# Hybrid layer: chunked window attention plus gated recurrence, prefill and decode

A Trainium2 kernel in Tile, and a series of changes to it. Each change is traced through the code, then its result is given.

The kernel walks three superblocks of tokens, each in two blocks, and for every superblock it runs four recurrence heads (`proj_g`, `proc_g`) and four attention head pairs (`proj_a`, `proc_a`). `x_steps` normalizes rows of `x`, transposes them on the Tensor engine and stores them as a high part `xh` and a residual `xl`, and `project` multiplies both by split weights into PSUM and hands each block to an evacuation function. Mixed outputs go by DMA to the `mixd` tensors in DRAM, and `out_phase` reads them back, multiplies by `w_out`, adds the input and normalizes. SBUF is divided into the pools `cst`, `wk`, `pa`, `px` and `pg`, with `pw` taking the place of `pg` near the end. Dependencies between tiles are tracked, and a slot passes to the next tile of its tag when all accessors of the earlier tile are done.

## The inputs

The reference program's inputs, by name, type and shape:

~~~text
x_prompt: float32 [1, 2048, 1024]
x_sample: float32 [1, 64, 1024]
cache_attn_k: float32 [1, 1, 512, 8, 64]
cache_attn_v: float32 [1, 1, 512, 8, 64]
state_hgrn: float32 [1, 1, 4, 128, 128]
ln_in_g: float32 [1, 1024]
w_in: float32 [1, 1024, 4096]
rel_bias: float32 [1, 8, 257]
lb_gamma: float32 [2, 512]
hg_norm_g: float32 [1, 4, 128]
w_out: float32 [1, 1024, 1024]
ln_f_g: float32 [1024]
~~~

## The kernel

This version passes the check below.

~~~python
from contextlib import ExitStack
import concourse.bass as bass
import concourse.tile as tile
from concourse import mybir
from concourse.masks import make_identity
from concourse._compat import with_exitstack
F32 = mybir.dt.float32
F32R = mybir.dt.float32r
U32 = mybir.dt.uint32
AF = mybir.ActivationFunctionType
ALU = mybir.AluOpType
PSUM = bass.MemoryType.PSUM
DRAM = bass.MemoryType.DRAM
P = 128
D = 1024
KT = D // P
SEQ = 2048
DEC = 64
WIN = 512
NPAIR = 4
NHB = 4
EPS = 1e-6
WBUFS = 2
RAWB = 2
XNB = 3
ACCB = 2
TRB = 2
BIG = 1e30
XTAG = [["tr", "tr"], ["s", "acc"], ["s", "acc"]]
WARM = [14, 4, 4]
FIRST_TAGS = ["tr", "s", "tr"]
FIRST_POOL = [0, 0, 0]
SUPER = [
    (0, 768, [(0, 384), (384, 384)]),
    (768, 768, [(0, 384), (384, 384)]),
    (1536, 576, [(0, 256), (256, 320)]),
]
@with_exitstack
def hymba_step(
    ctx: ExitStack,
    tc: tile.TileContext,
    x_prompt,
    x_sample,
    cache_k,
    cache_v,
    state_in,
    ln_in_g,
    w_in,
    rel_rev,
    lb_gamma,
    hg_norm_g,
    w_out,
    ln_f_g,
    y_prompt,
    y_sample,
    nk_prompt,
    nv_prompt,
    ns_prompt,
    nk_sample,
    nv_sample,
    ns_sample,
):
    nc = tc.nc
    act = nc.scalar
    dve = nc.vector
    pool = nc.gpsimd
    pe = nc.tensor
    sp = nc.sync
    act.preload_act_table_set("natural_log_exp_and_others")
    cst = ctx.enter_context(tc.tile_pool(name="cst", bufs=1))
    wk = ctx.enter_context(tc.tile_pool(name="wk", bufs=2))
    dr = ctx.enter_context(tc.tile_pool(name="dr", bufs=1, space=DRAM))
    ps = ctx.enter_context(tc.tile_pool(name="ps", bufs=2, space=PSUM))
    uid = [0]
    def T(pool_, shape, dt, tag, **kw):
        uid[0] += 1
        return pool_.tile(list(shape), dt, tag=tag, name=f"{tag}_{uid[0]}", **kw)
    def psum(tag, shape=(P, 512), bufs=None):
        return T(ps, shape, F32, tag, bufs=bufs)
    def acc_ps():
        return psum("acc", bufs=ACCB)
    def s_ps():
        return psum("s", (P, 2, 512), bufs=1)
    def tr_ps():
        return psum("tr", bufs=TRB)
    def pv_ps():
        return psum("pv", bufs=1)
    def f32(ap):
        return ap.bitcast(F32)
    ident = T(cst, [P, P], F32, "ident")
    make_identity(nc, ident)
    flip = T(cst, [P, P], F32, "flip")
    ones = T(cst, [P, P], F32R, "ones")
    mask = T(cst, [P, P], U32, "mask")
    eps_t = T(cst, [P, 1], F32, "eps")
    pool.memset(eps_t, EPS)
    one_t = T(cst, [P, 1], F32, "one")
    pool.memset(one_t, 1.0)
    reset = T(cst, [P, 384], F32, "reset")
    zeros = T(cst, [P, DEC], F32, "zeros")
    asb = [T(cst, [P, P], F32, f"asb{i}") for i in range(3)]
    g_norm = T(cst, [P, NHB], F32, "gnorm")
    lb = T(cst, [P, NHB], F32, "lb")
    oml = T(cst, [P, NHB], F32, "oml")
    st_p = [T(cst, [P, P], F32, f"stp{h}") for h in range(NHB)]
    st_s = T(cst, [P, NHB, P], F32, "sts")
    def late_constants():
        maskf = asb[0]
        pool.memset(maskf, 1.0)
        dve.tensor_copy(ones, maskf)
        pool.affine_select(out=maskf, in_=maskf, pattern=[[1, P]], compare_op=ALU.is_ge, fill=0.0,
                           base=0, channel_multiplier=-1)
        dve.tensor_copy(mask, maskf)
        pool.memset(flip, 1.0)
        pool.affine_select(out=flip, in_=flip, pattern=[[1, P]], compare_op=ALU.is_equal, fill=0.0,
                           base=-(P - 1), channel_multiplier=1)
        pool.memset(zeros, 0.0)
        pool.memset(reset, 1.0)
        pool.memset(reset.rearrange("p (b t) -> p b t", t=32)[:, :, 0:1], 0.0)
        for a in asb:
            pool.memset(a, 0.0)
        sp.dma_start(g_norm, hg_norm_g)
        lbg = T(cst, [P, 2, NHB], F32, "lbg")
        sp.dma_start(lbg, lb_gamma)
        lmx = T(cst, [P, NHB], F32, "lmx")
        le = T(cst, [P, 2, NHB], F32, "le")
        dve.tensor_tensor(lmx, lbg[:, 0], lbg[:, 1], ALU.max)
        for i in range(2):
            dve.tensor_sub(le[:, i], lbg[:, i], lmx)
        act.activation(le, le, AF.Exp)
        dve.tensor_add(lmx, le[:, 0], le[:, 1])
        dve.reciprocal(lmx, lmx)
        dve.tensor_mul(lb, le[:, 0], lmx)
        dve.tensor_scalar(oml, lb, -1.0, 1.0, ALU.mult, ALU.add)
        sp.dma_start(st_s, state_in.rearrange("h k v -> k h v"))
    mixd = [T(dr, [8, P, n], F32, f"mixd{i}") for i, (_, n, _) in enumerate(SUPER)]
    carry = [[T(dr, [P, 5, 512], F32, f"carry{s}_{p}") for p in range(NPAIR)] for s in range(2)]
    biasd = [T(dr, [P, 2, 640], F32, f"biasd{p}") for p in range(NPAIR)]
    def load_bias(sb, p):
        nb = T(wk, [P, 2, 640], F32, "bias", bufs=1)
        if sb:
            sp.dma_start(nb, biasd[p])
            return nb
        win = T(wk, [P, 4, P], F32, "ck", bufs=1).rearrange("p (h a) c -> p h (a c)", h=2)
        sp.dma_start(win, bass.AP(rel_rev.tensor, 2 * p * 383, [[1, P], [383, 2], [1, 256]]))
        far = T(wk, [P, 2], F32, "far", bufs=1)
        sp.dma_start(far, bass.AP(rel_rev.tensor, 2 * p * 383, [[0, P], [383, 2]]))
        pw = acc_ps()
        pe.matmul(pw, flip, win.rearrange("p h c -> p (h c)"), start=True, stop=True)
        for h in range(2):
            dve.tensor_scalar(nb[:, h, 0:384], reset, 0.0, far[:, h : h + 1], ALU.mult, ALU.subtract)
        dve.tensor_scalar(nb[:, :, 384:640], pw.rearrange("p (h c) -> p h c", h=2), -1.0, None, ALU.mult)
        dve.memset(nb[64:128, :, 0:64], BIG)
        dve.memset(nb[0:64, :, 576:640], BIG)
        sp.dma_start(biasd[p], nb)
        return nb
    pa = ctx.enter_context(tc.tile_pool(name="pa", bufs=1))
    px = ctx.enter_context(tc.tile_pool(name="px", bufs=1))
    stkG = ExitStack()
    pg = stkG.enter_context(tc.tile_pool(name="pg", bufs=1, side="right"))
    g_in = T(px, [P, D], F32, "gin")
    def load_gain(g):
        sp.dma_start(g_in, g.rearrange("(o d) -> o d", o=1).broadcast_to([P, D]))
    def rstd_of(ss, rows, n):
        r = T(wk, [P, 1], F32, "rstd", bufs=4)
        act.activation(r[:rows], ss[:rows], AF.Ln, bias=eps_t[:rows], scale=1.0 / n)
        act.activation(r[:rows], r[:rows], AF.Exp, scale=-0.5)
        return r
    def x_rows(tok, rows):
        if tok < SEQ:
            return x_prompt[tok : tok + rows, :]
        return x_sample[tok - SEQ : tok - SEQ + rows, :]
    def x_steps(sb, i, xt):
        t0, n, blocks = SUPER[sb]
        off, bn = blocks[i]
        xs = []
        def step(c):
            if not xs:
                xs.append(T(px, [P, KT, 384], F32R, "xh", bufs=2))
                xs.append(T(px, [P, KT, 384], F32R, "xl", bufs=2))
                xt.append((xs[0], xs[1], off, bn))
            xh, xl = xs
            rows = min(P, bn - c)
            xn = T(px, [P, D], F32, "xn", bufs=XNB)
            sp.dma_start(xn[:rows], x_rows(t0 + off + c, rows))
            if t0 + off + c == 0:
                load_gain(ln_in_g)
            junk = T(px, [P, D], mybir.dt.bfloat16, "junk", bufs=1)
            ss = T(wk, [P, 1], F32, "ss", bufs=4)
            act.activation(junk[:rows], xn[:rows], AF.Square, accum_out=ss[:rows])
            r = rstd_of(ss, rows, D)
            eng = pool if t0 + off == 0 and FIRST_POOL[c // P] else dve
            eng.scalar_tensor_tensor(xn[:rows], xn[:rows], r[:rows], g_in[:rows], ALU.mult, ALU.mult)
            tag = XTAG[sb][i]
            first = t0 + off == 0
            if first:
                tag = FIRST_TAGS[c // P]
            if tag == "s":
                ptiles = [(0, 8, s_ps().rearrange("p h c -> p (h c)"))]
            else:
                ptiles = [(k0, k0 + 4, None) for k0 in (0, 4)]
            for k0, k1, pt in ptiles:
                if pt is None:
                    pt = acc_ps() if tag == "acc" else psum(tag, bufs={"g": 1, "tr": TRB, "pv": 1}[tag])
                for kt in range(k0, k1):
                    pe.transpose(pt[:, (kt - k0) * P : (kt - k0) * P + rows], xn[:rows, kt * P : (kt + 1) * P],
                                 ident[:rows, :rows])
                src = pt.rearrange("p (j t) -> p j t", t=P)[:, :, :rows]
                dh = xh[:, k0:k1, c : c + rows]
                dl = xl[:, k0:k1, c : c + rows]
                act.copy(dh, src)
                dve.tensor_sub(dl, src, f32(dh))
        return [lambda c=c: step(c) for c in range(0, bn, P)]
    def load_w(nt):
        wh = T(px, [P, KT, P], F32R, "wh", bufs=WBUFS)
        wl = T(px, [P, KT, P], F32R, "wl", bufs=WBUFS)
        raw = T(px, [P, KT, P], F32, "wraw", bufs=RAWB)
        sp.dma_start(raw, w_in[nt].rearrange("p (k n) -> p k n", k=KT))
        act.copy(wh, raw)
        pool.tensor_sub(wl, raw, f32(wh))
        return wh, wl
    def project(nt, xt, evac):
        wh, wl = load_w(nt)
        for xh, xl, off, bn in xt:
            acc = acc_ps()
            for kt in range(KT):
                for i, (w, x) in enumerate(((wh, xh), (wh, xl), (wl, xh))):
                    pe.matmul(acc[:, :bn], w[:, kt, :], x[:, kt, :bn],
                              start=(kt == 0 and i == 0), stop=(kt == KT - 1 and i == 2))
            evac(acc[:, :bn], off, bn)
            if between:
                between.pop(0)()
    between = []
    def parts(xt, split):
        if split is None:
            yield xt
            return
        for i, steps in enumerate(split):
            between.extend(steps)
            yield [xt[i]]
            while between:
                between.pop(0)()
    def sigmoid(dst, src, bn):
        act.activation(dst, src, AF.Exp, scale=-1.0)
        act.activation(dst, dst, AF.Ln, bias=one_t)
        act.activation(dst, dst, AF.Exp, scale=-1.0)
    def split_k(src, kd, kl, c0, n):
        act.copy(kd[0:64, 0, c0 : c0 + n], src[0:64])
        act.copy(kd[64:128, 1, c0 : c0 + n], src[64:128])
        dve.tensor_sub(kl[0:64, c0 : c0 + n], src[0:64], f32(kd[0:64, 0, c0 : c0 + n]))
        dve.tensor_sub(kl[64:128, c0 : c0 + n], src[64:128], f32(kd[64:128, 1, c0 : c0 + n]))
        dve.tensor_copy(kd[64:128, 0, c0 : c0 + n], kd[0:64, 0, c0 : c0 + n])
        dve.tensor_copy(kd[0:64, 1, c0 : c0 + n], kd[64:128, 1, c0 : c0 + n])
    def split_v(src, v, t0, nt, rows):
        s4 = src.rearrange("p t (h d) -> p t h d", h=2)
        dh = v[:rows, t0 : t0 + nt, 0::3, :]
        act.copy(dh, s4)
        dve.tensor_sub(v[:rows, t0 : t0 + nt, 1:3, :], s4, f32(dh))
    def proj_a(sb, p, xt, split=None):
        t0, n, _ = SUPER[sb]
        q = T(pa, [P, 2, 768], F32R, "q", bufs=2)
        kd = T(pa, [P, 2, 1280], F32R, "kd")
        kl = T(pa, [P, 1280], F32R, "kl")
        v = T(pa, [P, 10, 4, 64], F32R, "v")
        sg = T(pa, [P, 768], F32, "sga", bufs=2)
        last = sb == len(SUPER) - 1
        if sb:
            cd = carry[sb - 1][p]
            sp.dma_start(f32(kd[:, :, 0:512]), cd[:, 0:2, :])
            sp.dma_start(f32(kl[:, 0:512]), cd[:, 2, :])
            sp.dma_start(f32(v[:, 0:4].rearrange("p t s d -> p (t s d)")),
                         cd[:, 3:5, :].rearrange("p a c -> p (a c)"))
        def ev_q(acc, off, bn):
            c = slice(off, off + bn)
            act.activation(q[0:64, 0, c], acc[0:64], AF.Copy, scale=-0.125)
            act.activation(q[64:128, 1, c], acc[64:128], AF.Copy, scale=-0.125)
            dve.scalar_tensor_tensor(q[64:128, 0, c], acc[0:64], -0.125, f32(q[0:64, 0, c]),
                                     ALU.mult, ALU.subtract)
            dve.scalar_tensor_tensor(q[0:64, 1, c], acc[64:128], -0.125, f32(q[64:128, 1, c]),
                                     ALU.mult, ALU.subtract)
        def ev_k(acc, off, bn):
            split_k(acc, kd, kl, 512 + off, bn)
            if last:
                kn = T(wk, [P, 384], F32, "vT", bufs=2)
                act.copy(kn[:, :bn], acc)
                to_rows(kn, off, bn, nk_prompt, nk_sample, None)
        def to_rows(src, off, bn, out_p, out_s, v_):
            pt = acc_ps()
            nt = (bn + P - 1) // P
            full = bn // P
            for j in range(nt):
                r = min(P, bn - j * P)
                pe.transpose(pt[:r, j * P : (j + 1) * P], src[:, j * P : j * P + r], ident)
            for a, b, rows in ((0, full, P), (full, nt, bn - full * P)):
                if b <= a:
                    continue
                s3 = pt[:rows, a * P : b * P].rearrange("p (t d) -> p t d", d=P)
                if v_ is not None:
                    split_v(s3, v_, 4 + off // P + a, b - a, rows)
                if out_p is not None:
                    st = T(wk, [P, 384], F32, "sig", bufs=2).rearrange("p (t d) -> p t d", d=P)
                    dve.tensor_copy(st[:rows, : b - a], s3)
                    row = off + a * P
                    if row < WIN:
                        sp.dma_start(
                            out_p[row : row + (b - a) * P, p * P : (p + 1) * P].rearrange("(t q) d -> q t d", q=P),
                            st[:, : b - a])
                    else:
                        sp.dma_start(out_s[:, p * P : (p + 1) * P], st[:rows, 0])
        def ev_v(acc, off, bn):
            vt = T(wk, [P, 384], F32, "vT", bufs=2)
            act.copy(vt[:, :bn], acc)
            to_rows(vt, off, bn, nv_prompt if last else None, nv_sample if last else None, v)
        def ev_g(acc, off, bn):
            sig = T(wk, [P, 384], F32, "sig", bufs=2)
            sigmoid(sig[:, :bn], acc, bn)
            dve.tensor_mul(sg[:, off : off + bn], sig[:, :bn], acc)
        bias = load_bias(sb, p)
        for part in parts(xt, split):
            project(12 + p, part, ev_g)
            project(0 + p, part, ev_q)
            project(4 + p, part, ev_k)
            project(8 + p, part, ev_v)
        if not last:
            cd = carry[sb][p]
            sp.dma_start(cd[:, 0:2, :], f32(kd[:, :, n : n + 512]))
            sp.dma_start(cd[:, 2, :], f32(kl[:, n : n + 512]))
            sp.dma_start(cd[:, 3:5, :].rearrange("p a c -> p (a c)"),
                         f32(v[:, n // P : n // P + 4].rearrange("p t s d -> p (t s d)")))
        return q, kd, kl, v, sg, bias
    def softmax_rows(h, q, kd, kl, bias, qc, rows, spans, bcol, nk):
        sps = s_ps()
        hs = slice(0, 64) if h == 0 else slice(64, 128)
        for i, (k0, kn) in enumerate(spans):
            pe.matmul(sps[:rows, i, :kn], q[:, h, qc : qc + rows], kd[:, h, k0 : k0 + kn], start=True, stop=False)
        for i, (k0, kn) in enumerate(spans):
            pe.matmul(sps[:rows, i, :kn], q[hs, h, qc : qc + rows], kl[hs, k0 : k0 + kn], start=False, stop=True)
        s = T(wk, [P, 640], F32, "s", bufs=2)
        nm = T(wk, [P, 2], F32, "nm", bufs=4)
        if len(spans) == 1 or spans[0][1] == spans[1][1]:
            ns, kn = len(spans), spans[0][1]
            dve.tensor_tensor_reduce(
                s[:rows, :nk].rearrange("p (a c) -> p a c", a=ns), sps[:rows, :ns, :kn],
                bias[:rows, h, bcol : bcol + nk].rearrange("p (a c) -> p a c", a=ns),
                1.0, 3e38, ALU.add, ALU.min, nm[:rows, 0:1])
        else:
            c0 = 0
            for i, (k0, kn) in enumerate(spans):
                dve.tensor_tensor_reduce(s[:rows, c0 : c0 + kn], sps[:rows, i, :kn],
                                         bias[:rows, h, bcol + c0 : bcol + c0 + kn],
                                         1.0, 3e38, ALU.add, ALU.min, nm[:rows, i : i + 1])
                c0 += kn
            dve.tensor_tensor(nm[:rows, 0:1], nm[:rows, 0:1], nm[:rows, 1:2], ALU.min)
        return softmax_exp(s, nm, rows, nk)
    def softmax_exp(s, nm, rows, nk):
        sm = T(wk, [P, 1], F32, "sm", bufs=4)
        pr = T(wk, [P, 640], F32, "pr", bufs=2)
        act.activation(pr[:rows, :nk], s[:rows, :nk], AF.Exp, bias=nm[:rows, 0:1], scale=-1.0,
                       accum_out=sm[:rows])
        dve.reciprocal(sm[:rows], sm[:rows])
        pool.tensor_tensor(pr[:rows, :nk], pr[:rows, :nk], sm[:rows].to_broadcast([rows, nk]), ALU.mult)
        return pr
    def finish_pv(h, pv, ol, qn):
        hs, ls = (slice(0, 64), slice(64, 128)) if h == 0 else (slice(64, 128), slice(0, 64))
        act.copy(ol[hs, :qn], pv[ls, 0, :qn])
        for i in range(2):
            dve.tensor_add(ol[hs, :qn], ol[hs, :qn], pv[hs, i, :qn])
    def split_p(pt, pieces):
        ph = T(wk, [P, 2, 512], F32R, "ph", bufs=2)
        for kr, a, b in pieces:
            act.copy(ph[:kr, 0, a:b], pt[:kr, a:b])
            dve.tensor_sub(ph[:kr, 1, a:b], pt[:kr, a:b], f32(ph[:kr, 0, a:b]))
        return ph
    def vcols(v, t, h, rows):
        return v[:rows, t, 2 * h : 2 * h + 2, :].rearrange("p s d -> p (s d)")
    def pv_group(h, v, items, qn):
        pv = pv_ps().rearrange("p (s q) -> p s q", s=2)
        groups, cur, used = [], [], 0
        for it in items:
            w = sum(x[2] for x in it[2])
            if used + w > 512:
                groups.append(cur)
                cur, used = [], 0
            cur.append((it, used))
            used += w
        groups.append(cur)
        k = 0
        for g in groups:
            pt = tr_ps()
            wid = 0
            krows = g[0][0][1]
            for it, off in g:
                t, kr, qs = it
                o = off
                for pr, c, rows, qo in qs:
                    pe.transpose(pt[:kr, o : o + rows], pr[:rows, c : c + kr], ident[:rows, :rows])
                    o += rows
                wid = o
            ph = split_p(pt, [(krows, 0, wid)])
            for it, off in g:
                t, kr, qs = it
                w = sum(x[2] for x in qs)
                q0 = qs[0][3]
                pe.matmul(pv[:, :, q0 : q0 + w], vcols(v, t, h, kr), ph[:kr, :, off : off + w],
                          start=(k == 0), stop=(k == len(items) - 1))
                k += 1
        return pv
    def proc_a(sb, p, data):
        q, kd, kl, v, sg, bias = data
        t0, n, _ = SUPER[sb]
        npr = min(n, SEQ - t0)
        for g0 in range(0, npr, 256):
            mix = T(wk, [P, 256], F32, "mixa", bufs=2)
            for h in range(2):
                prs = []
                for b in range(2):
                    blk = (t0 + g0) // P + b
                    nk = min(5, blk + 1) * P
                    qc = g0 + b * P
                    kend = 512 + qc + P
                    k0 = kend - nk
                    if nk == 640:
                        spans = [(k0, 320), (k0 + 320, 320)]
                    else:
                        spans = [(k0, nk)]
                    prs.append((softmax_rows(h, q, kd, kl, bias, qc, P, spans, 640 - nk, nk), nk))
                b0 = (t0 + g0) // P
                kt_lo = max(0, b0 - 4)
                items = []
                def piece(kt, b):
                    pr, nk = prs[b]
                    first = b0 + b + 1 - nk // P
                    return (pr, (kt - first) * P, P, b * P)
                base = t0 // P - 4
                full = [kt for kt in range(max(0, b0 - 3), b0 + 1)]
                for kt in full:
                    items.append((kt - base, P, [piece(kt, 0), piece(kt, 1)]))
                if b0 - 4 >= 0:
                    items.append((b0 - 4 - base, P, [piece(b0 - 4, 0)]))
                items.append((b0 + 1 - base, P, [piece(b0 + 1, 1)]))
                pv = pv_group(h, v, items, 256)
                finish_pv(h, pv, mix, 256)
            pool.tensor_mul(mix, mix, sg[:, g0 : g0 + 256])
            sp.dma_start(mixd[sb][p, :, g0 : g0 + 256], mix)
        if npr < n:
            sample_a(sb, p, data, npr)
    def sample_a(sb, p, data, c0):
        q, kd, kl, v, sg, bias = data
        ck = T(wk, [P, 4, P], F32, "ck", bufs=1)
        sp.dma_start(ck, cache_k[:, p * P : (p + 1) * P].rearrange("(t q) d -> q t d", q=P))
        pt = tr_ps()
        for j in range(4):
            pe.transpose(pt[:, j * P : (j + 1) * P], ck[:, j, :], ident)
        split_k(pt, kd, kl, 0, 512)
        cv = T(wk, [P, 4, P], F32, "ck", bufs=1)
        sp.dma_start(cv, cache_v[:, p * P : (p + 1) * P].rearrange("(t q) d -> q t d", q=P))
        split_v(cv, v, 0, 4, P)
        spans = [(0, 512), (512 + c0, DEC)]
        sps = s_ps()
        s = T(wk, [P, 640], F32, "s", bufs=2)
        nm = T(wk, [P, 2], F32, "nm", bufs=4)
        z = c0 + DEC
        d = z + DEC
        dve.tensor_copy(q[:, :, z : z + 3 * DEC].rearrange("p h (a c) -> p h a c", a=3),
                        zeros.unsqueeze(1).unsqueeze(1).to_broadcast([P, 2, 3, DEC]))
        dve.tensor_copy(q[:, 1, d : d + DEC], f32(q[:, 1, c0:z]))
        dve.tensor_copy(q[0:64, 0, d : d + DEC], f32(q[0:64, 0, c0:z]))
        dve.tensor_copy(q[64:128, 0, d + DEC : d + 2 * DEC], f32(q[64:128, 1, c0:z]))
        for i, (k0, kn) in enumerate(spans):
            for h in range(2):
                pe.matmul(sps[:, i, :kn], q[:, h, (c0, z)[h] : (c0, z)[h] + P], kd[:, h, k0 : k0 + kn],
                          start=(h == 0), stop=False)
        for i, (k0, kn) in enumerate(spans):
            pe.matmul(sps[:, i, :kn], q[:, 0, d : d + P], kl[:, k0 : k0 + kn], start=False, stop=True)
        for h in range(2):
            hs = slice(64 * h, 64 * h + 64)
            for i, kn in enumerate((512, DEC)):
                dve.tensor_tensor_reduce(s[hs, i * 512 : i * 512 + kn], sps[hs, i, :kn],
                                         bias[hs, h, 64 * h + i * 512 : 64 * h + i * 512 + kn],
                                         1.0, 3e38, ALU.add, ALU.min, nm[hs, i : i + 1])
        dve.tensor_tensor(nm[:, 0:1], nm[:, 0:1], nm[:, 1:2], ALU.min)
        pr = softmax_exp(s, nm, P, 576)
        pt = tr_ps()
        for j in range(4):
            pe.transpose(pt[:, j * P : (j + 1) * P], pr[:, j * P : (j + 1) * P], ident)
        p5 = tr_ps()
        pe.transpose(p5[:DEC, :P], pr[:, 512:576], ident)
        ps_ = [split_p(pt, [(P, 0, 512)]), split_p(p5, [(DEC, 0, P)])]
        mix = T(wk, [P, 256], F32, "mixa", bufs=2)
        pv = pv_ps().rearrange("p (h s q) -> p h s q", h=2, s=2)[:, :, :, :DEC]
        for h in range(2):
            for j in range(5):
                kr = P if j < 4 else DEC
                cc = (j % 4) * P + h * DEC
                pe.matmul(pv[:, h], vcols(v, j if j < 4 else 4 + c0 // P, h, kr), ps_[j // 4][:kr, :, cc : cc + DEC],
                          start=(j == 0), stop=(j == 4))
            finish_pv(h, pv[:, h], mix, DEC)
        pool.tensor_mul(mix[:, :DEC], mix[:, :DEC], sg[:, c0 : c0 + DEC])
        sp.dma_start(mixd[sb][p, :, c0 : c0 + DEC], mix[:, :DEC])
    def proj_g(sb, h, xt, split=None):
        qs = T(pg, [P, 768], F32, "gq", bufs=1)
        kk = T(pg, [P, 768], F32, "gk", bufs=1)
        bc = T(pg, [P, 768], F32, "gb", bufs=1)
        iv = T(pg, [P, 6, P], F32, "gi", bufs=1)
        sg = T(pg, [P, 768], F32, "gg", bufs=1)
        def ev_f(acc, off, bn):
            c = slice(off, off + bn)
            f = T(wk, [P, 384], F32, "sig", bufs=2)
            sigmoid(f[:, :bn], acc, bn)
            dve.tensor_scalar(f[:, :bn], f[:, :bn], oml[:, h : h + 1], lb[:, h : h + 1], ALU.mult, ALU.add)
            dve.tensor_scalar(kk[:, c], f[:, :bn], -1.0, 1.0, ALU.mult, ALU.add)
            act.activation(f[:, :bn], f[:, :bn], AF.Ln)
            dve.tensor_tensor_scan(bc[:, c], reset[:, :bn], f[:, :bn], 0.0, ALU.mult, ALU.add)
        def ev_q(acc, off, bn):
            sig = T(wk, [P, 384], F32, "sig", bufs=2)
            sigmoid(sig[:, :bn], acc, bn)
            dve.tensor_mul(qs[:, off : off + bn], sig[:, :bn], acc)
        def ev_i(acc, off, bn):
            it = T(wk, [P, 384], F32, "vT", bufs=2)
            act.copy(it[:, :bn], acc)
            pt = acc_ps()
            full = bn // P
            for j in range((bn + P - 1) // P):
                r = min(P, bn - j * P)
                pe.transpose(pt[:r, j * P : (j + 1) * P], it[:, j * P : j * P + r], ident)
            t = off // P
            act.copy(iv[:, t : t + full, :], pt[:, : full * P].rearrange("p (t d) -> p t d", d=P))
            if bn % P:
                r = bn % P
                act.copy(iv[:r, t + full, :], pt[:r, full * P : (full + 1) * P])
        def ev_g(acc, off, bn):
            sig = T(wk, [P, 384], F32, "sig", bufs=2)
            sigmoid(sig[:, :bn], acc, bn)
            dve.tensor_mul(sg[:, off : off + bn], sig[:, :bn], acc)
        for part in parts(xt, split):
            project(20 + h, part, ev_f)
            project(16 + h, part, ev_q)
            project(24 + h, part, ev_i)
            project(28 + h, part, ev_g)
        return qs, kk, bc, iv, sg
    batch_no = [0]
    def proc_g(sb, h, data):
        qs, kk, bc, iv, sg = data
        t0, n, blocks = SUPER[sb]
        for off, bn in blocks:
            nb = bn // 32
            c = slice(off, off + bn)
            b3 = bc[:, c].rearrange("p (b t) -> p b t", t=32)
            def tmp(tag):
                return T(pg, [P, 384], F32, tag, bufs=1)
            def v3(t):
                return t[:, :bn].rearrange("p (b t) -> p b t", t=32)
            bm, bl = tmp("bm"), tmp("bl")
            dve.tensor_tensor(v3(bm), b3, b3[:, :, 15:16].to_broadcast([P, nb, 32]), ALU.subtract)
            dve.tensor_tensor(v3(bl), b3[:, :, 31:32].to_broadcast([P, nb, 32]), b3, ALU.subtract)
            q0, k0, q1, k1 = tmp("q0"), tmp("k0"), tmp("q1"), tmp("k1")
            eb = tmp("eb")
            act.activation(q0[:, :bn], bm[:, :bn], AF.Exp)
            act.activation(k0[:, :bn], bm[:, :bn], AF.Exp, scale=-1.0)
            act.activation(eb[:, :bn], bc[:, c], AF.Exp)
            act.activation(k1[:, :bn], bl[:, :bn], AF.Exp)
            dve.tensor_mul(q0[:, :bn], q0[:, :bn], qs[:, c])
            dve.tensor_mul(k0[:, :bn], k0[:, :bn], kk[:, c])
            dve.tensor_mul(q1[:, :bn], eb[:, :bn], qs[:, c])
            dve.tensor_mul(k1[:, :bn], k1[:, :bn], kk[:, c])
            nprc = max(0, min(bn, SEQ - t0 - off)) // P
            chunks = [(i * P, 4, False) for i in range(nprc)]
            if bn % P:
                chunks.append((nprc * P, 2, True))
            E = v3(eb)[:, :, 31]
            pf = T(wk, [P, 12], F32, "pf", bufs=2)
            sf = T(wk, [P, 12], F32, "sf", bufs=2)
            et = T(wk, [P, 3], F32, "et", bufs=2)
            fq = T(wk, [P, 3, 2], F32, "fq", bufs=2)
            fk = T(wk, [P, 3, 2], F32, "fk", bufs=2)
            pool.memset(pf, 1.0)
            pool.memset(sf, 1.0)
            pool.memset(fq, 1.0)
            pool.memset(fk, 1.0)
            if nprc:
                E4 = E[:, : 4 * nprc].rearrange("p (c j) -> p c j", j=4)
                P4 = pf[:, : 4 * nprc].rearrange("p (c j) -> p c j", j=4)
                S4 = sf[:, : 4 * nprc].rearrange("p (c j) -> p c j", j=4)
                tm = pool.tensor_tensor
                pool.tensor_copy(P4[:, :, 1], E4[:, :, 0])
                tm(P4[:, :, 2], P4[:, :, 1], E4[:, :, 1], ALU.mult)
                tm(P4[:, :, 3], P4[:, :, 2], E4[:, :, 2], ALU.mult)
                tm(et[:, :nprc], P4[:, :, 3], E4[:, :, 3], ALU.mult)
                pool.tensor_copy(S4[:, :, 2], E4[:, :, 3])
                tm(S4[:, :, 1], S4[:, :, 2], E4[:, :, 2], ALU.mult)
                tm(S4[:, :, 0], S4[:, :, 1], E4[:, :, 1], ALU.mult)
                pool.tensor_copy(fq[:, :nprc, 1], E4[:, :, 2])
                pool.tensor_copy(fk[:, :nprc, 0], E4[:, :, 1])
            if bn % P:
                b = 4 * nprc
                pool.tensor_copy(pf[:, b + 1 : b + 2], E[:, b : b + 1])
                pool.tensor_copy(sf[:, b : b + 1], E[:, b + 1 : b + 2])
                pool.tensor_tensor(et[:, nprc : nprc + 1], E[:, b : b + 1], E[:, b + 1 : b + 2], ALU.mult)
            qh, kh = tmp("bm"), tmp("bl")
            dve.tensor_tensor(v3(qh), v3(q1), pf[:, :nb].unsqueeze(2).to_broadcast([P, nb, 32]), ALU.mult)
            dve.tensor_tensor(v3(kh), v3(k1), sf[:, :nb].unsqueeze(2).to_broadcast([P, nb, 32]), ALU.mult)
            q2 = T(pg, [P, 3, 2, 32], F32, "q2", bufs=1)
            k2 = T(pg, [P, 3, 2, 32], F32, "k2", bufs=1)
            if nprc:
                q14 = q1[:, : nprc * P].rearrange("p (c j t) -> p c j t", j=4, t=32)
                k14 = k1[:, : nprc * P].rearrange("p (c j t) -> p c j t", j=4, t=32)
                dve.tensor_tensor(q2[:, :nprc], q14[:, :, 2:4], fq[:, :nprc].unsqueeze(3).to_broadcast([P, nprc, 2, 32]), ALU.mult)
                dve.tensor_tensor(k2[:, :nprc], k14[:, :, 0:2], fk[:, :nprc].unsqueeze(3).to_broadcast([P, nprc, 2, 32]), ALU.mult)
            ob = tmp("ob")
            for i, (cc, nbk, smp) in enumerate(chunks):
                w = nbk * 32
                ti = (off + cc) // P
                zero = t0 + off + cc == 0
                S = st_s[:, h] if smp else st_p[h]
                A = asb[batch_no[0] % 3]
                batch_no[0] += 1
                pg_ = psum("g", bufs=1)
                pe.matmul(pg_[:w, 0:w], k0[:, cc : cc + w], q0[:, cc : cc + w], start=True, stop=True)
                for j in range(0, nbk, 2):
                    a, b = cc + 32 * j, cc + 32 * j + 32
                    pe.matmul(pg_[32 * j : 32 * j + 32, 32 * j + 32 : 32 * j + 64],
                              k1[:, a : a + 32], q1[:, b : b + 32], start=True, stop=True)
                if nbk == 4:
                    pe.matmul(pg_[0:64, 64:128], k2[:, i].rearrange("p j t -> p (j t)"),
                              q2[:, i].rearrange("p j t -> p (j t)"), start=True, stop=True)
                pe.transpose(pg_[:w, 128:256], kh[:, cc : cc + w], ident)
                kn = T(pg, [P, P], F32, "kn", bufs=2)
                dve.copy_predicated(A[:w, :w], mask[:w, :w], pg_[:w, :w])
                act.copy(kn[:w], pg_[:w, 128:256])
                pe.matmul(pg_[:, 256:384], kn[:w], iv[:w, ti, :], start=True, stop=True)
                if not zero:
                    pe.matmul(pg_[:, 384 : 384 + w], S, qh[:, cc : cc + w], start=True, stop=False)
                pe.matmul(pg_[:, 384 : 384 + w], iv[:w, ti, :], A[:w, :w], start=zero, stop=True)
                if zero:
                    dve.tensor_copy(S, pg_[:, 256:384])
                else:
                    dve.scalar_tensor_tensor(S, S, et[:, i : i + 1], pg_[:, 256:384], ALU.mult, ALU.add)
                act.copy(ob[:, cc : cc + w], pg_[:, 384 : 384 + w])
                if smp:
                    sp.dma_start(ns_sample[h], S)
                elif t0 + off + cc + P == SEQ:
                    sp.dma_start(ns_prompt[h], S)
            o2, o2l = T(pg, [P, 384], F32R, "q0"), T(pg, [P, 384], F32R, "q1")
            of = tmp("k1")
            act.activation(o2[:, :bn], ob[:, :bn], AF.Square)
            pool.tensor_mul(of[:, :bn], ob[:, :bn], ob[:, :bn])
            dve.tensor_sub(o2l[:, :bn], of[:, :bn], f32(o2[:, :bn]))
            pn = psum("g", bufs=1)
            pe.matmul(pn[:, :bn], ones, o2[:, :bn], start=True, stop=False)
            pe.matmul(pn[:, :bn], ones, o2l[:, :bn], start=False, stop=True)
            rs = tmp("k0")
            act.activation(rs[:, :bn], pn[:, :bn], AF.Ln, bias=eps_t, scale=1.0 / P)
            act.activation(rs[:, :bn], rs[:, :bn], AF.Exp, scale=-0.5)
            og = T(pg, [P, 384], F32, "og", bufs=1)
            dve.scalar_tensor_tensor(og[:, :bn], ob[:, :bn], g_norm[:, h : h + 1], rs[:, :bn], ALU.mult, ALU.mult)
            pool.tensor_mul(og[:, :bn], og[:, :bn], sg[:, c])
            sp.dma_start(mixd[sb][4 + h, :, c], og[:, :bn])
    def load_wo(kt, hi, lo):
        raw = T(px, [P, D], F32, "xn", bufs=XNB)
        sp.dma_start(raw, w_out[kt * P : (kt + 1) * P, :])
        act.copy(hi, raw)
        (dve if kt % 2 else pool).tensor_sub(lo, raw, f32(hi))
        return hi, lo
    def load_wo_three(kts):
        hi = T(px, [P, KT, 384], F32R, "xh", bufs=2).rearrange("p k n -> p (k n)")
        lo = T(px, [P, KT, 384], F32R, "xl", bufs=2).rearrange("p k n -> p (k n)")
        return [load_wo(kt, hi[:, i * D : (i + 1) * D], lo[:, i * D : (i + 1) * D]) for i, kt in enumerate(kts)]
    def out_phase(wo, sb):
        t0, n, _ = SUPER[sb]
        tiles = list(range(0, n, P))
        if n % P:
            tiles = tiles[-1:] + tiles[:-1]
        for c in tiles:
            rows = min(P, n - c)
            tok = t0 + c
            mr = T(px, [P, KT, P], F32, "wraw", bufs=RAWB)
            sp.dma_start(mr[:, :, :rows], mixd[sb][:, :, c : c + rows].rearrange("f p t -> p f t"))
            xr = T(px, [P, D], F32, "xn", bufs=XNB)
            sp.dma_start(xr[:rows], x_rows(tok, rows))
            mh = T(px, [P, KT, P], F32R, "wh", bufs=WBUFS)
            ml = T(px, [P, KT, P], F32R, "wl", bufs=WBUFS)
            act.copy(mh[:, :, :rows], mr[:, :, :rows])
            if rows == P:
                dve.tensor_sub(ml, mr, f32(mh))
            else:
                dve.tensor_sub(mh[:, :, rows : 2 * rows], mr[:, :, :rows], f32(mh[:, :, :rows]))
            sq = []
            def square(hs):
                junk = T(px, [P, D], mybir.dt.bfloat16, "junk", bufs=1)
                sq.append(T(wk, [P, 1], F32, "ss", bufs=4))
                act.activation(junk[:rows, :512], xr[:rows, hs], AF.Square, accum_out=sq[-1][:rows])
            for half in range(2):
                hs = slice(half * 512, half * 512 + 512)
                acc = acc_ps()
                if rows == P:
                    mm = [(m[:, kt, :], w[:, hs]) for kt, (wh, wl) in enumerate(wo)
                          for m, w in ((mh, wh), (ml, wh), (mh, wl))]
                    for i, (m, w) in enumerate(mm):
                        pe.matmul(acc, m, w, start=(i == 0), stop=(i == len(mm) - 1))
                    dve.tensor_add(xr[:, hs], xr[:, hs], acc)
                    square(hs)
                    continue
                for kt, (wh, wl) in enumerate(wo):
                    last = kt == KT - 1
                    if last:
                        pe.matmul(acc[:rows], mh[:, kt, :rows], wl[:, hs], start=False, stop=False)
                    pe.matmul(acc[: 2 * rows], mh[:, kt, : 2 * rows], wh[:, hs], start=(kt == 0), stop=last)
                    if not last:
                        pe.matmul(acc[:rows], mh[:, kt, :rows], wl[:, hs], start=False, stop=False)
                lo = T(wk, [P, 640], F32, "s", bufs=2)
                act.copy(lo[:rows, :512], acc[rows : 2 * rows])
                dve.tensor_add(xr[:rows, hs], xr[:rows, hs], acc[:rows])
                dve.tensor_add(xr[:rows, hs], xr[:rows, hs], lo[:rows, :512])
                square(hs)
            b0 = T(wk, [P, 1], F32, "ss", bufs=4)
            dve.tensor_scalar(b0[:rows], sq[0][:rows], 1.0 / D, EPS, ALU.mult, ALU.add)
            r = T(wk, [P, 1], F32, "rstd", bufs=4)
            act.activation(r[:rows], sq[1][:rows], AF.Ln, bias=b0[:rows], scale=1.0 / D)
            act.activation(r[:rows], r[:rows], AF.Exp, scale=-0.5)
            y = y_prompt[tok : tok + rows, :] if tok < SEQ else y_sample
            end = sb == len(SUPER) - 1 and c == tiles[-1]
            for a, b in ((0, 512), (512, D)) if end else ((0, D),):
                dve.scalar_tensor_tensor(xr[:rows, a:b], xr[:rows, a:b], r[:rows], g_in[:rows, a:b],
                                         ALU.mult, ALU.mult)
                sp.dma_start(y[:, a:b], xr[:rows, a:b])
    nsb = len(SUPER)
    xt, nxt = [], []
    spin = psum("g", bufs=1)
    for i, step in enumerate(x_steps(0, 0, xt)):
        for _ in range(WARM[i]):
            pe.matmul(spin[:, :P], ident, ident, start=True, stop=True)
        step()
    late_constants()
    for sb in range(nsb):
        last = sb == nsb - 1
        for g in range(4):
            if g == 0:
                dg = proj_g(sb, g, xt, [x_steps(sb, 1, xt), []])
            else:
                dg = proj_g(sb, g, xt)
            proc_g(sb, g, dg)
            if last and g == 3:
                stkG.close()
                load_gain(ln_f_g)
                pw = ctx.enter_context(tc.tile_pool(name="pw", bufs=1, side="right"))
                da = proj_a(sb, g, xt, [[], []])
                wo = load_wo_three(range(0, 3))
                wo += load_wo_three(range(3, 5))
                wo += [load_wo(kt, T(pw, [P, D], F32R, f"woh{kt}"), T(pw, [P, D], F32R, f"wol{kt}"))
                       for kt in range(5, 8)]
            elif g == 3:
                da = proj_a(sb, g, xt, [[], x_steps(sb + 1, 0, nxt)])
                xt, nxt = nxt, []
            else:
                da = proj_a(sb, g, xt)
            proc_a(sb, g, da)
    for sb in range(nsb):
        out_phase(wo, sb)
_INS = ['x_prompt', 'x_sample', 'cache_attn_k', 'cache_attn_v', 'state_hgrn', 'ln_in_g', 'w_in',
        'rel_bias', 'lb_gamma', 'hg_norm_g', 'w_out', 'ln_f_g']
_OUTS = [((2048, 1024), 'float32'), ((64, 1024), 'float32'), ((512, 512), 'float32'), ((512, 512), 'float32'),
         ((4, 128, 128), 'float32'), ((64, 512), 'float32'), ((64, 512), 'float32'), ((4, 128, 128), 'float32')]
_SHAPES = [(1, 2048, 1024), (1, 64, 1024), (1, 1, 512, 8, 64), (1, 1, 512, 8, 64), (1, 1, 4, 128, 128),
           (1, 1, 64, 8, 64), (1, 1, 64, 8, 64), (1, 1, 4, 128, 128)]
def _layout(name, a):
    import numpy as np
    if name == 'x_prompt':
        return a.reshape(2048, 1024)
    if name == 'x_sample':
        return a.reshape(64, 1024)
    if name in ('cache_attn_k', 'cache_attn_v'):
        return a.reshape(512, 512)
    if name == 'state_hgrn':
        return a.reshape(4, 128, 128)
    if name == 'ln_in_g':
        return a.reshape(1024)
    if name == 'w_in':
        return a.reshape(8, 128, 32, 128).transpose(2, 1, 0, 3).reshape(32, 128, 1024)
    if name == 'rel_bias':
        return np.concatenate([np.repeat(a[0][:, 256:], 127, axis=1), a[0][:, :0:-1]], axis=1)
    if name == 'lb_gamma':
        return a.reshape(2, 4, 128).transpose(2, 0, 1)
    if name == 'hg_norm_g':
        return a.reshape(4, 128).transpose(1, 0)
    if name == 'w_out':
        return a.reshape(1024, 1024)
    return a
def kernel(**inputs):
    import numpy as _np
    import concourse.bacc as _bacc
    import concourse.tile as _tile
    from concourse import mybir as _mybir
    from concourse.bass_utils import run_bass_kernel_spmd as _run
    nc = _bacc.Bacc("TRN2", target_bir_lowering=False, num_devices=1)
    arrays, args = {}, []
    for name in _INS:
        a = _np.ascontiguousarray(_layout(name, _np.asarray(inputs[name])))
        arrays[f"in_{name}_dram"] = a
        args.append(nc.dram_tensor(f"in_{name}_dram", a.shape, _mybir.dt.from_np(a.dtype), kind="ExternalInput").ap())
    for i, (shape, dtype) in enumerate(_OUTS):
        dt = _mybir.dt.from_np(_np.dtype(dtype))
        args.append(nc.dram_tensor(f"out_{i}_dram", shape, dt, kind="ExternalOutput").ap())
    with _tile.TileContext(nc, schedule_with_timeline_sim=True) as tc:
        hymba_step(tc, *args)
    r = _run(nc, [arrays], core_ids=[0])
    return tuple(_np.asarray(r.results[0][f"out_{i}_dram"]).reshape(s) for i, s in enumerate(_SHAPES))
~~~

## The check

Each version is built for the chip and then run in the instruction-level simulator with its race detector on. The run must end, and the outputs must be finite and agree with the reference within bounds. A version can fail by a data race (a PSUM bank conflict among them), a semaphore race, a deadlock, NaN or inf, wrong values, a read of memory that it has not written, or a refusal by the build. The simulator fills memory that was never written with NaN and refuses most reads of bytes that still belong to an earlier tile. Tile gives a tile its slot at its first write; tiles of one tag take their slots in the order in which the code first writes them, while other ready work may be reordered; a deadlock over slots is found when the kernel is built.

## Change 1, to the kernel above

~~~diff
--- before.py
+++ after.py
@@ -22,7 +22,7 @@
 EPS = 1e-6
 WBUFS = 2
 RAWB = 2
-XNB = 3
+XNB = 5
 ACCB = 2
 TRB = 2
 BIG = 1e30
@@ -258,7 +258,7 @@
         dve.tensor_sub(v[:rows, t0 : t0 + nt, 1:3, :], s4, f32(dh))
     def proj_a(sb, p, xt, split=None):
         t0, n, _ = SUPER[sb]
-        q = T(pa, [P, 2, 768], F32R, "q", bufs=2)
+        q = T(pa, [P, 2, 768], F32R, "q", bufs=1)
         kd = T(pa, [P, 2, 1280], F32R, "kd")
         kl = T(pa, [P, 1280], F32R, "kl")
         v = T(pa, [P, 10, 4, 64], F32R, "v")
~~~

The change raises `XNB` from 3 to 5 and cuts the `q` tag in pool `pa` from two buffers to one. Two things are to be checked: whether the added `xn` slots, less the removed `q` slot, fit in SBUF with all other open pools, and whether the last reads of `q` in `proc_a` and `sample_a` can complete before the next `proj_a` writes it.

The `xn` tag grows by 2 × 4,096 = 8,192 bytes per partition, and one `q` slot of 2 × 768 × 4 = 6,144 bytes goes away. `px` becomes 100,352 bytes. `pa` becomes 6,144 for `q`, 10,240 for `kd`, 5,120 for `kl`, 10,240 for `v` and 6,144 for `sga`, in all 37,888. With 9,728 for `cst` and 34,784 for `wk`, the four pools hold 182,752 bytes. A partition offers 224 KiB less 16 KiB of descriptor scratch, 212,992 bytes, which leaves at most 30,240. `pg` needs 15,360 for its five 768-column tiles, 13,824 for nine 384-column tags, 1,536 for `q2` and `k2` and 1,024 for `kn`, in all 31,744. It is short by at least 1,504 bytes, so the build cannot place it.

The single `q` slot is safe in itself. The loop calls `proc_a(sb, g, da)`, and `sample_a` inside it, before the next `proj_a`, whose `ev_q` is the next first write. Those reads wait on nothing from that later call. The net growth of 2,048 bytes decides.

Verdict: the build refuses it.

Result: the version was refused by the build.

~~~text
ValueError: Not enough space for pool "pg" with 31 kb per partition, max_allocated=0 in MemoryType.SB. There was 29.375 kb per partition left
  Pool allocated at kernel.py:160
  line 804, in kernel: hymba_step(tc, *args)
~~~

## Change 2, to the kernel above

~~~diff
--- before.py
+++ after.py
@@ -460,18 +460,16 @@
         s = T(wk, [P, 640], F32, "s", bufs=2)
         nm = T(wk, [P, 2], F32, "nm", bufs=4)
         z = c0 + DEC
-        d = z + DEC
-        dve.tensor_copy(q[:, :, z : z + 3 * DEC].rearrange("p h (a c) -> p h a c", a=3),
-                        zeros.unsqueeze(1).unsqueeze(1).to_broadcast([P, 2, 3, DEC]))
-        dve.tensor_copy(q[:, 1, d : d + DEC], f32(q[:, 1, c0:z]))
-        dve.tensor_copy(q[0:64, 0, d : d + DEC], f32(q[0:64, 0, c0:z]))
-        dve.tensor_copy(q[64:128, 0, d + DEC : d + 2 * DEC], f32(q[64:128, 1, c0:z]))
+        dve.tensor_copy(q[:, :, z : z + DEC], zeros.unsqueeze(1).to_broadcast([P, 2, DEC]))
+        dve.tensor_copy(q[:, 1, z + DEC : z + 2 * DEC], f32(q[:, 1, c0 : c0 + DEC]))
         for i, (k0, kn) in enumerate(spans):
             for h in range(2):
-                pe.matmul(sps[:, i, :kn], q[:, h, (c0, z)[h] : (c0, z)[h] + P], kd[:, h, k0 : k0 + kn],
-                          start=(h == 0), stop=False)
+                pe.matmul(sps[:, i, :kn], q[:, h, (c0, z)[h] : (c0, z)[h] + P],
+                          kd[:, h, k0 : k0 + kn], start=(h == 0), stop=False)
         for i, (k0, kn) in enumerate(spans):
-            pe.matmul(sps[:, i, :kn], q[:, 0, d : d + P], kl[:, k0 : k0 + kn], start=False, stop=True)
+            for h in range(2):
+                hs = slice(64 * h, 64 * h + 64)
+                pe.matmul(sps[:, i, :kn], q[hs, h, (c0, z)[h] : (c0, z)[h] + P], kl[hs, k0 : k0 + kn], start=False, stop=(h == 1))
         for h in range(2):
             hs = slice(64 * h, 64 * h + 64)
             for i, kn in enumerate((512, DEC)):
~~~

The change has `sample_a` build fewer padded columns in `q` and replaces each span's full-height `kl` matmul by two 64-partition matmuls, one per head. Two things are to be checked: whether the columns of `q` read for each head hold its queries and zeros in the right order, and whether both `kl` matmuls accumulate into the same `sps` region without loss or collision.

`c0` is 512 and `DEC` is 64, so `z` is 576. Head 0 reads columns 512 to 639 of `q[:, 0]`: 64 query columns, then the zeros written at 576 to 639. Head 1 reads columns 576 to 703 of `q[:, 1]`: zeros first, then the queries copied to 640 to 703. Output rows 0 to 63 therefore belong to head 0 and rows 64 to 127 to head 1, and the columns are right.

The new `kl` matmuls take `q[hs, h, ...]` and `kl[hs, ...]`, so for one `i` the first uses row tile 0 of the array and the second row tile 64. Both have 128 stationary columns and write all 128 partitions of `sps[:, i, :kn]`, one bank. They are adjacent on the Tensor engine, with only program order between them, and different row tiles run concurrently. The Trainium skill, page "PSUM — Partial Sum Buffer", says that two such writes into one bank and quadrant collide and that software must order them. At `i` 0 they already overlap across 512 columns, which is the race.

Verdict: it fails with a data race.

Result: the version failed with a data race.

~~~text
PsumBankConflict: PSUM bank conflict (core 0): PE WRITE(s_2218_10433) and the earlier PE WRITE(s_2218_10433) both use PSUM bank 3, partitions 0-31, and nothing orders them: the earlier instruction is PE instruction #5380 and engine PE is only synchronized with PE instructions through #5364. PSUM collision: two Tensor Engine matmuls from different row tiles (stationary operands at SBUF partitions 0 and 64, tiling mode 64x128) write the same PSUM bank quadrant (partitions 0-127 and 0-127) without ordering. The PE array runs different row tiles of one tiling mode concurrently; on trn2 this is NRT error 1004 (PSUM_COLLISION) at 4 or more fp32 columns per matmul and silently wrong sums at 1-2 columns. Order the two with a semaphore wait, or put them on different banks. (neuron-cc's scheduler fences such pairs, in a pass concourse does not run; Tile serializes the accesses to each PSUM bank.)
[cut]
~~~

## Change 3, to the kernel above

~~~diff
--- before.py
+++ after.py
@@ -27,6 +27,10 @@
 TRB = 2
 BIG = 1e30
 XTAG = [["tr", "tr"], ["s", "acc"], ["s", "acc"]]
+AT_A = 1
+AT_L = 3
+AT_G = 1
+AT_F = 4
 WARM = [14, 4, 4]
 FIRST_TAGS = ["tr", "s", "tr"]
 FIRST_POOL = [0, 0, 0]
@@ -66,6 +70,7 @@
     pool = nc.gpsimd
     pe = nc.tensor
     sp = nc.sync
+    SILU = pool
     act.preload_act_table_set("natural_log_exp_and_others")
     cst = ctx.enter_context(tc.tile_pool(name="cst", bufs=1))
     wk = ctx.enter_context(tc.tile_pool(name="wk", bufs=2))
@@ -216,7 +221,7 @@
         wl = T(px, [P, KT, P], F32R, "wl", bufs=WBUFS)
         raw = T(px, [P, KT, P], F32, "wraw", bufs=RAWB)
         sp.dma_start(raw, w_in[nt].rearrange("p (k n) -> p k n", k=KT))
-        act.copy(wh, raw)
+        dve.tensor_copy(wh, raw)
         pool.tensor_sub(wl, raw, f32(wh))
         return wh, wl
     def project(nt, xt, evac):
@@ -231,19 +236,34 @@
             if between:
                 between.pop(0)()
     between = []
-    def parts(xt, split):
+    def group(jobs, xt, split, at):
         if split is None:
-            yield xt
+            for nt, evac in jobs:
+                project(nt, xt, evac)
             return
+        fresh = len(xt) == 1
+        if not fresh:
+            for nt, evac in jobs[:at]:
+                project(nt, xt, evac)
         for i, steps in enumerate(split):
             between.extend(steps)
-            yield [xt[i]]
+            for nt, evac in jobs[:at] if fresh else jobs[at:]:
+                project(nt, [xt[i]], evac)
             while between:
                 between.pop(0)()
+        if fresh:
+            for nt, evac in jobs[at:]:
+                project(nt, xt, evac)
     def sigmoid(dst, src, bn):
         act.activation(dst, src, AF.Exp, scale=-1.0)
         act.activation(dst, dst, AF.Ln, bias=one_t)
         act.activation(dst, dst, AF.Exp, scale=-1.0)
+    def silu(dst, tmp, src, bn):
+        act.activation(tmp[:, :bn], src, AF.Exp, scale=-1.0)
+        dve.tensor_copy(dst, src)
+        act.activation(tmp[:, :bn], tmp[:, :bn], AF.Ln, bias=one_t)
+        act.activation(tmp[:, :bn], tmp[:, :bn], AF.Exp, scale=-1.0)
+        SILU.tensor_mul(dst, dst, tmp[:, :bn])
     def split_k(src, kd, kl, c0, n):
         act.copy(kd[0:64, 0, c0 : c0 + n], src[0:64])
         act.copy(kd[64:128, 1, c0 : c0 + n], src[64:128])
@@ -258,7 +278,7 @@
         dve.tensor_sub(v[:rows, t0 : t0 + nt, 1:3, :], s4, f32(dh))
     def proj_a(sb, p, xt, split=None):
         t0, n, _ = SUPER[sb]
-        q = T(pa, [P, 2, 768], F32R, "q", bufs=2)
+        q = T(pa, [P, 2, 768], F32R, "q", bufs=1)
         kd = T(pa, [P, 2, 1280], F32R, "kd")
         kl = T(pa, [P, 1280], F32R, "kl")
         v = T(pa, [P, 10, 4, 64], F32R, "v")
@@ -281,7 +301,7 @@
         def ev_k(acc, off, bn):
             split_k(acc, kd, kl, 512 + off, bn)
             if last:
-                kn = T(wk, [P, 384], F32, "vT", bufs=2)
+                kn = T(wk, [P, 384], F32, "vT", bufs=1)
                 act.copy(kn[:, :bn], acc)
                 to_rows(kn, off, bn, nk_prompt, nk_sample, None)
         def to_rows(src, off, bn, out_p, out_s, v_):
@@ -308,19 +328,14 @@
                     else:
                         sp.dma_start(out_s[:, p * P : (p + 1) * P], st[:rows, 0])
         def ev_v(acc, off, bn):
-            vt = T(wk, [P, 384], F32, "vT", bufs=2)
+            vt = T(wk, [P, 384], F32, "vT", bufs=1)
             act.copy(vt[:, :bn], acc)
             to_rows(vt, off, bn, nv_prompt if last else None, nv_sample if last else None, v)
         def ev_g(acc, off, bn):
             sig = T(wk, [P, 384], F32, "sig", bufs=2)
-            sigmoid(sig[:, :bn], acc, bn)
-            dve.tensor_mul(sg[:, off : off + bn], sig[:, :bn], acc)
+            silu(sg[:, off : off + bn], sig, acc, bn)
         bias = load_bias(sb, p)
-        for part in parts(xt, split):
-            project(12 + p, part, ev_g)
-            project(0 + p, part, ev_q)
-            project(4 + p, part, ev_k)
-            project(8 + p, part, ev_v)
+        group([(12 + p, ev_g), (0 + p, ev_q), (4 + p, ev_k), (8 + p, ev_v)], xt, split, AT_A if not last else AT_L)
         if not last:
             cd = carry[sb][p]
             sp.dma_start(cd[:, 0:2, :], f32(kd[:, :, n : n + 512]))
@@ -410,7 +425,7 @@
         t0, n, _ = SUPER[sb]
         npr = min(n, SEQ - t0)
         for g0 in range(0, npr, 256):
-            mix = T(wk, [P, 256], F32, "mixa", bufs=2)
+            mix = T(wk, [P, 256], F32, "mixa", bufs=1)
             for h in range(2):
                 prs = []
                 for b in range(2):
@@ -486,7 +501,7 @@
         p5 = tr_ps()
         pe.transpose(p5[:DEC, :P], pr[:, 512:576], ident)
         ps_ = [split_p(pt, [(P, 0, 512)]), split_p(p5, [(DEC, 0, P)])]
-        mix = T(wk, [P, 256], F32, "mixa", bufs=2)
+        mix = T(wk, [P, 256], F32, "mixa", bufs=1)
         pv = pv_ps().rearrange("p (h s q) -> p h s q", h=2, s=2)[:, :, :, :DEC]
         for h in range(2):
             for j in range(5):
@@ -513,10 +528,9 @@
             dve.tensor_tensor_scan(bc[:, c], reset[:, :bn], f[:, :bn], 0.0, ALU.mult, ALU.add)
         def ev_q(acc, off, bn):
             sig = T(wk, [P, 384], F32, "sig", bufs=2)
-            sigmoid(sig[:, :bn], acc, bn)
-            dve.tensor_mul(qs[:, off : off + bn], sig[:, :bn], acc)
+            silu(qs[:, off : off + bn], sig, acc, bn)
         def ev_i(acc, off, bn):
-            it = T(wk, [P, 384], F32, "vT", bufs=2)
+            it = T(wk, [P, 384], F32, "vT", bufs=1)
             act.copy(it[:, :bn], acc)
             pt = acc_ps()
             full = bn // P
@@ -530,13 +544,8 @@
                 act.copy(iv[:r, t + full, :], pt[:r, full * P : (full + 1) * P])
         def ev_g(acc, off, bn):
             sig = T(wk, [P, 384], F32, "sig", bufs=2)
-            sigmoid(sig[:, :bn], acc, bn)
-            dve.tensor_mul(sg[:, off : off + bn], sig[:, :bn], acc)
-        for part in parts(xt, split):
-            project(20 + h, part, ev_f)
-            project(16 + h, part, ev_q)
-            project(24 + h, part, ev_i)
-            project(28 + h, part, ev_g)
+            silu(sg[:, off : off + bn], sig, acc, bn)
+        group([(20 + h, ev_f), (16 + h, ev_q), (24 + h, ev_i), (28 + h, ev_g)], xt, split, AT_G if sb else AT_F)
         return qs, kk, bc, iv, sg
     batch_no = [0]
     def proc_g(sb, h, data):
~~~

The change replaces `parts` by `group`, adds `silu`, copies `wh` on the Vector engine, and gives `q`, `vT` and `mixa` one buffer each. Two things are to be checked: whether `group` runs every job once per block with no read of an `xh` or `xl` tile after its slot passes on, and whether the single-slot tags are released before their next first write.

`group` has three paths. With `split` None, every job runs on all of `xt`. At `g == 0` `xt` holds one block, so `fresh` is true: `jobs[:at]` run on `xt[0]`, the queued steps append block 1, `jobs[:at]` run on `xt[1]`, and `jobs[at:]` run on both. In `proj_a` at `g == 3` `xt` holds two: `jobs[:at]` run on both, then `jobs[at:]` on each. Every job meets every block once. Steps for the next superblock enter `between` only at `i == 1`, when all jobs have read `xt[0]`, whose `xh` and `xl` slots they take. Block 1's slots pass on in the next `proj_g` or in `load_wo_three`, after the remaining jobs.

All three `vT` sites say `bufs=1`, and each tile's transposes stand in its own evacuation. `mixa` is last read by its DMA to `mixd`, before the next `finish_pv`. `q` is last read in `proc_a` or `sample_a`, before the next `proj_a`. Each first write thus waits only on earlier code, and no circle forms. The Pool multiply in `silu` touches SBUF only.

Verdict: it passes the check.

Result: the version passed the check.
